# A change to a kernel

A Trainium2 kernel in Tile. Each change is traced through the code before it is run; then its result is given, and at the end why.

## The inputs

From the reference program:

~~~python
D_MODEL = 1024
BATCH = 1
SEQ = 256
DEPTH = 2
N_BRANCH = 4
HEAD_DIM = 64
BRANCH_WIDTH = D_MODEL // N_BRANCH
N_HEADS = BRANCH_WIDTH // HEAD_DIM
NORM_EPS = 1e-6
RW_DECAY_LORA = 64
RW_AAA_LORA = 64
RW_GATE_LORA = 128
RW_DECAY_SCALE = 0.606531
RW_LN_EPS = 64e-5
SB_BLOCK = 128
RET_CHUNK = 128
RET_GN_EPS = 1e-5
ROPE_BASE = 10000.0
CONV_WIDTH = 31
CONV_LN_EPS = 1e-5
D_FF = 2816
N_EXPERTS = 8
TOP_K = 2
D_FF_EXPERT = 1408
MOE_BLOCK = 256
RW_IN = 3 * BRANCH_WIDTH + RW_DECAY_LORA + RW_AAA_LORA + RW_GATE_LORA
SB_IN = 3 * BRANCH_WIDTH
RET_IN = 4 * BRANCH_WIDTH
CONV_IN = 2 * BRANCH_WIDTH
N_IN = RW_IN + SB_IN + RET_IN + CONV_IN
MIX_SPLITS = [RW_IN, RW_IN + SB_IN, RW_IN + SB_IN + RET_IN]
RW_SPLITS = [BRANCH_WIDTH, 2 * BRANCH_WIDTH, 3 * BRANCH_WIDTH,
             3 * BRANCH_WIDTH + RW_DECAY_LORA, 3 * BRANCH_WIDTH + RW_DECAY_LORA + RW_AAA_LORA]
N_A_LAYERS = DEPTH // 2
N_B_LAYERS = DEPTH - N_A_LAYERS
LRU_WIDTH = D_MODEL
LRU_HEADS = 8
def setup_inputs(seed=0):
    out = dict(first_inputs(seed))
    for name, value in second_inputs(seed + 1).items():
        if name != "x":
            out[name + "_2"] = value
    return out
def setup_inputs(seed=0):
    import zlib
    import numpy as np
    out = dict(_drawn_inputs(seed))
    spreads = {}
    factors = {'rw_k_k': 3.069,
     'rw_ln_b': 8.0,
     'conv_b': 4.878,
     'conv_ln_b': 8.0,
     'a_norm_2': 5.052,
     'a_gate_b_2': 8.0,
     'kv_norm_2': 8.0,
     'k_norm_2': 8.0,
     'cmp_pos_2': 28.139,
     'cmp_b1_2': 51.428,
     'cmp_b2_2': 37.368,
     'b_norm_2': 8.0,
     'b_gate_b_2': 64.0,
     'q_norm_2': 8.0,
     'f_norm_2': 3.169}
    for name, (base, spread) in spreads.items():
        noise = np.random.default_rng([zlib.crc32(name.encode()), seed]).standard_normal(out[name].shape)
        drawn = base * np.exp(spread * noise) if base else spread * noise
        out[name] = __import__('jax').numpy.asarray(drawn.astype(out[name].dtype))
    for name, factor in factors.items():
        out[name] = (out[name] * factor).astype(out[name].dtype)
    return out
~~~

## The kernel

This version passes the check below. Parts that the changes do not touch are left out, as marked.

~~~python
from contextlib import ExitStack
import numpy as np
import concourse.bass as bass
import concourse.tile as tile
from concourse import mybir
F32 = mybir.dt.float32
F32R = mybir.dt.float32r
BF16 = mybir.dt.bfloat16
I32 = mybir.dt.int32
U8 = mybir.dt.uint8
AF = mybir.ActivationFunctionType
ALU = mybir.AluOpType
AX = mybir.AxisListType
PSUM = bass.MemoryType.PSUM
RAW, NHL, SUB = 3, 3, 1024
SB = 4
P = 128
S = 256
D = 1024
KD = D // P
H = 4
HD = 64
C = 256
RWS = 0.606531
EPS = 1e-6
def _chunk_fm(w, cols, kgroups):
    out = []
    k = w.shape[0] // P
    wk = w.reshape(k, P, w.shape[1])
    for c in cols:
        k0 = 0
        for kg in kgroups:
            piece = wk[k0:k0 + kg][:, :, c]
            out.append(np.ascontiguousarray(piece.transpose(1, 0, 2)).reshape(P, -1))
            k0 += kg
    return out
QC = [np.arange(0, 512), np.arange(512, 792), np.arange(792, 1072)]
def _cols(n, c):
    return [np.arange(i, min(i + c, n)) for i in range(0, n, c)]
class Pack:
    def __init__(self):
        self.parts, self.at, self.n = [], {}, 0
    def add(self, name, a):
        a = np.asarray(a, np.float32)
        self.at[name] = (self.n, a.shape[1])
        self.parts.append(a)
        self.n += a.shape[1]
    def col(self, name, v):
        v = np.asarray(v)
        self.add(name, v.reshape(-1, P).T)
    def row(self, name, v):
        v = np.asarray(v).reshape(1, -1)
        self.add(name, np.broadcast_to(v, (P, v.shape[1])))
    def array(self):
        return np.ascontiguousarray(np.concatenate(self.parts, axis=1))
def _pad_rows(w, top, total=P):
    out = np.zeros((total, w.shape[1]), np.float32)
    out[top:top + w.shape[0]] = w
    return out
def consts():
    c = Pack()
# ... lines 62 to 81 left out
    c.add("dec", dec.reshape(P, H * S))
    return c
def masks():
    i = np.arange(P)
    c = {}
    c["su"] = i[:, None] < i[None, :]
    c["iu"] = i[:, None] <= i[None, :]
    for lev in range(7):
        b = 1 << lev
        r, q = i[:, None] // b, i[None, :] // b
        c[f"ml{lev}"] = (r % 2 == 1) & (q == r - 1)
        c[f"mu{lev}"] = (q % 2 == 1) & (r == q - 1)
    return c
def nsa_consts():
    c = {}
    half = HD // 2
    fr = np.power(np.float32(10000.0), -np.arange(half, dtype=np.float32) / half).astype(np.float32)
    def tab(pos):
        ang = pos.astype(np.float32)[:, None] * fr[None, :]
        co, si = np.cos(ang), np.sin(ang)
        return np.concatenate([co, co], axis=1), np.concatenate([-si, si], axis=1)
    co, si = tab(np.arange(S))
    c["cos"] = co.reshape(2, P, HD).transpose(1, 0, 2).reshape(P, 2 * HD)
# ... lines 105 to 115 left out
    c["mkB"] = np.concatenate([tri, zero, tri], axis=1)
    return c
def mix_cols():
    rw = np.arange(1024)
    sb = 1024 + np.arange(768)
    ret = 1792 + np.arange(1024)
    cv = 2816 + np.arange(512)
    fm = [rw[:512], rw[512:], cv, ret[:512], ret[768:]]
    tm = [sb[:512], np.concatenate([sb[512:], ret[512:768]])]
    return fm, tm
def layout(inp, phases):
    a = {}
    g = {k: np.asarray(v) for k, v in inp.items()}
    a["xT"] = np.ascontiguousarray(g["x"].reshape(S, KD, P).transpose(2, 1, 0)).reshape(P, KD * S)
    gv = Pack()
    mv = []
    for l in range(2):
        gv.col(f"norm_mix{l}", g["norm_mix"][l])
        gv.col(f"norm_ffn{l}", g["norm_ffn"][l])
        v = Pack()
        mv.append(v)
        for n in ("rw_mu", "rw_w0", "rw_a0", "rw_k_k", "rw_k_a", "rw_r_k", "rw_ln_w", "rw_ln_b", "ret_gn",
                  "conv_b", "conv_ln_w", "conv_ln_b"):
            v.col(n, g[n][l].reshape(-1))
        v.col("conv_dw", g["conv_dw"][l].reshape(-1))
        v.col("sbq", np.tile(g["sb_q_norm"][l], 2))
        v.col("sbk", np.tile(g["sb_k_norm"][l], 2))
        v.add("w2", _pad_rows(g["rw_w2"][l], 0))
        v.add("a2", _pad_rows(g["rw_a2"][l], 64))
        v.add("g2", g["rw_g2"][l])
    gv.col("a_norm", g["a_norm_2"][0])
    gv.col("kv_norm", g["kv_norm_2"])
    gv.col("b_norm", g["b_norm_2"][0])
    gv.col("f_norm0", g["f_norm_2"][0])
    gv.col("f_norm1", g["f_norm_2"][1])
    ev = Pack()
    ev.add("iota", np.broadcast_to(np.arange(P)[None, :], (P, P)))
    e = np.arange(8)
    ev.add("jlte", np.broadcast_to((e[None, :] < e[:, None]).reshape(1, 64), (P, 64)))
    ev.add("router", g["router"][0].reshape(KD, P, 8).transpose(1, 0, 2).reshape(P, 64))
    a["vec"] = gv.array()
    a["evec"] = ev.array()
    rv = Pack()
    rv.add("gw", g["a_gate_w_2"][0].transpose(2, 0, 1, 3).reshape(P, 2 * 8 * P))
    rv.col("gb", g["a_gate_b_2"][0].reshape(-1))
    rv.col("lam", g["a_lambda_2"][0])
    rv.col("cw", g["a_conv_w_2"][0].reshape(-1))
    rv.col("cb", g["a_conv_b_2"][0])
    a["rvec"] = rv.array()
    nv = Pack()
    for j in range(2):
        nv.row(f"b1{j}", g["cmp_b1_2"][j])
        nv.row(f"b2{j}", g["cmp_b2_2"][j])
        nv.add(f"pos{j}", g["cmp_pos_2"][j].reshape(16, P).T)
        nv.add(f"w2{j}", g["cmp_w2_2"][j].reshape(2, P, HD).transpose(1, 0, 2).reshape(P, 2 * HD))
    for j in range(3):
        nv.row(f"kg{j}", g["k_norm_2"][j])
    nv.row("qg", g["q_norm_2"][0])
    nv.row("gb", g["b_gate_b_2"][0])
    mk = Pack()
    for k, x in nsa_consts().items():
        (mk if k.startswith("mk") else nv).add(k, x)
    a["nvec"] = nv.array()
    a["nmsk"] = mk.array()
    for l in range(2):
        a[f"mvec{l}"] = mv[l].array()
    c = consts()
    a["cst"] = c.array()
    m = masks()
    a["msk"] = np.ascontiguousarray(np.concatenate([x for x in m.values()], axis=1).astype(np.float32))
    mat, o = {}, 0
    for k, x in m.items():
        mat[k] = (o, x.shape[1])
        o += x.shape[1]
    w = {}
    for l in range(2):
        fm, tm = mix_cols()
        w[f"w_in{l}"] = (_chunk_fm(g["w_in"][l], fm[:2], [4, 4]) + _chunk_fm(g["w_in"][l], tm, [4, 4])
                         + _chunk_fm(g["w_in"][l], fm[2:4], [4, 4]) + _chunk_fm(g["w_in"][l], fm[4:], [8]))
        for i in range(4):
            w[f"w_gate{l}{i}"] = _chunk_fm(g["w_gate"][l, i], _cols(D, 512), [4, 4])
            w[f"w_branch{l}{i}"] = _chunk_fm(g["w_branch"][l, i], [np.arange(D)], [2])
        w[f"w_out{l}"] = _chunk_fm(g["w_out"][l], _cols(D, 512), [4, 4])
    both = np.concatenate([g["ffn_w1"][0], g["ffn_w3"][0]], axis=1)
    w["ffn13"] = _chunk_fm(both, [np.concatenate([np.arange(i, i + 256), 2816 + np.arange(i, i + 256)])
                                  for i in range(0, 2816, 256)], [4, 4])
    w["ffn2"] = _chunk_fm(g["ffn_w2"][0], _cols(D, 256), [8, 8, 6])
    for i in range(2):
        fc = [np.concatenate([np.arange(j, j + 256), 2816 + np.arange(j, j + 256)]) for j in range(0, 2816, 256)]
        w[f"f13{i}"] = _chunk_fm(g["f_w_in_2"][i], fc, [4, 4])
        w[f"f2{i}"] = _chunk_fm(g["f_w_out_2"][i], _cols(D, 256), [8, 8, 6])
    w["a_in"] = _chunk_fm(g["a_w_in_2"][0], [np.arange(j, j + 512) for j in (1024, 1536, 0, 512)], [4, 4])
    w["a_out"] = _chunk_fm(g["a_w_out_2"][0], _cols(D, 512), [4, 4])
    kv = np.arange(1536).reshape(6, C)
    w["kv"] = _chunk_fm(g["kv_w_2"], [kv[[0, 1]].ravel(), kv[[2, 4]].ravel(), kv[[3, 5]].ravel()], [4, 4])
    w["b_in"] = _chunk_fm(g["b_w_in_2"][0], QC, [4, 4])
    w["b_out"] = _chunk_fm(g["b_w_out_2"][0], _cols(D, 512), [4, 4])
    for j in range(2):
        w[f"c1{j}"] = _chunk_fm(g["cmp_w1_2"][j], [np.arange(256)], [8, 8])
    for e in range(8):
        w1, w3 = g["moe_w1"][0, e], g["moe_w3"][0, e]
        pc = []
        for c_ in _cols(1408, 512):
            pc += _chunk_fm(w1, [c_], [4, 4]) + _chunk_fm(w3, [c_], [4, 4])
        w[f"m13{e}"] = pc
        w[f"m2{e}"] = _chunk_fm(g["moe_w2"][0, e], [np.arange(D)], [2, 2, 2, 2, 2, 1])
    for k, pieces in w.items():
        n = max(p.shape[1] for p in pieces)
        arr = np.zeros((len(pieces), P, n), np.float32)
        for j, p in enumerate(pieces):
            arr[j, :, :p.shape[1]] = p
        a["W" + k] = arr
    return a, dict(vec=gv.at, mvec=mv[0].at, evec=ev.at, rvec=rv.at, nvec=nv.at, cst=c.at, msk=mat)
class Prog:
    def __init__(self, ctx, tc, a, at):
        self.tc, self.nc, self.a, self.at = tc, tc.nc, a, at
        nc = self.nc
        self.cpool = ctx.enter_context(tc.tile_pool(name="cpool", bufs=1))
        self.ring = ctx.enter_context(tc.tile_pool(name="ring", bufs=1))
        self.act = ctx.enter_context(tc.tile_pool(name="act", bufs=1))
        self.pp = None
        self.ps = ctx.enter_context(tc.tile_pool(name="ps", bufs=1, space=PSUM))
        self.n = 0
        cst = a["cst"]
        self.cst = self.cpool.tile([P, cst.shape[1]], F32, name="cst")
        nc.scalar.dma_start(self.cst, cst)
        self.vec = self.cpool.tile([P, a["vec"].shape[1]], F32, name="vec")
        nc.gpsimd.dma_start(self.vec, a["vec"])
        self.pvec = None
        self.msk = self.cpool.tile([P, a["msk"].shape[1]], U8, name="msk")
        with tc.tile_pool(name="mtmp", bufs=1) as mp:
            m32 = mp.tile([P, a["msk"].shape[1]], F32, name="m32")
            nc.gpsimd.dma_start(m32, a["msk"])
            nc.gpsimd.tensor_copy(self.msk, m32)
        self.x = self.cpool.tile([P, KD, S], F32, name="x")
        nc.scalar.dma_start(self.x, a["xT"].rearrange("p (k t) -> p k t", k=KD))
        self.eps = {}
        for e in (1e-6, 1e-5, 64e-5):
            t = self.cpool.tile([P, 1], F32, name=f"eps{len(self.eps)}")
            nc.gpsimd.memset(t, e)
            self.eps[e] = t
    def c(self, name):
        o, n = self.at["cst"][name]
        return self.cst[:, o:o + n]
    def v(self, name, j=None):
        vec, at = (self.vec, self.at["vec"]) if name in self.at["vec"] else self.pvec
        o, n = at[name]
        return vec[:, o:o + n] if j is None else vec[:, o + j:o + j + 1]
    def phase_vec(self, ap, at):
        t = self.t([ap.shape[1]], "pvec", 1)
        self.nc.gpsimd.dma_start(t, ap)
        self.pvec = (t, self.at[at])
    def m(self, name):
        o, n = self.at["msk"][name]
        return self.msk[:, o:o + n]
    def nm(self, s):
        self.n += 1
        return f"{s}_{self.n}"
    def dbg(self, name, ap):
        if name in self.a:
            self.nc.sync.dma_start(self.a[name], ap)
    def bank(self, tag="lin"):
        return self.ps.tile([P, 512], F32, name=self.nm(tag), tag=tag, bufs=4)
    def t(self, shape, tag, bufs=2, dt=F32):
        return self.pp.tile([P] + list(shape), dt, name=self.nm(tag), tag=tag, bufs=bufs)
    def g(self, shape, tag, bufs=1, dt=F32):
        return self.act.tile([P] + list(shape), dt, name=self.nm(tag), tag=tag, bufs=bufs)
    def phase(self, name):
        prog = self
        class Phase:
            def __enter__(self):
                self.cm = prog.tc.tile_pool(name=prog.nm(name), bufs=1, reuse_waits="tile")
                prog.pp = self.cm.__enter__()
            def __exit__(self, *e):
                self.cm.__exit__(*e)
                prog.pp = None
        return Phase()
    def piece(self, ap, k, n):
        nc = self.nc
        raw = self.ring.tile([P, 2048], F32, name=self.nm("raw"), tag="raw", bufs=RAW)
        m = k * n
        nc.sync.dma_start(raw[:, :m], ap[:, :m])
        per = max(1, SUB // n)
        parts = []
        for k0 in range(0, k, per):
            kc = min(per, k - k0)
            hi = self.ring.tile([P, SUB], F32R, name=self.nm("whi"), tag="whi", bufs=NHL)
            lo = self.ring.tile([P, SUB], F32R, name=self.nm("wlo"), tag="wlo", bufs=NHL)
            src = raw[:, k0 * n:(k0 + kc) * n]
            with self.tc.high_priority():
                nc.scalar.copy(hi[:, :kc * n], src)
                nc.vector.tensor_sub(lo[:, :kc * n], src, hi[:, :kc * n].bitcast(F32))
            parts.append((k0, kc, hi[:, :kc * n].rearrange("p (k n) -> p k n", k=kc),
                          lo[:, :kc * n].rearrange("p (k n) -> p k n", k=kc)))
        return parts
    def fm(self, w, first, kgroups, nf, xhi, xlo, sink):
        nc = self.nc
        nk = sum(kgroups)
        parts = []
        k0 = 0
        for g, kg in enumerate(kgroups):
            parts += [(k0 + a, kc, hi, lo) for a, kc, hi, lo in self.piece(w[first + g], kg, nf * P)]
            k0 += kg
        banks = [self.bank() for _ in range((nf + 1) // 2)]
        for k0, kc, hi, lo in parts:
            last = k0 + kc == nk
            for f in range(nf):
                bank = banks[f // 2]
                o = bank[:, (f % 2) * S:(f % 2 + 1) * S]
                fs = slice(f * P, (f + 1) * P)
                end = last and (f % 2 == 1 or f == nf - 1)
                for k in range(kc):
                    kk = k0 + k
                    nc.tensor.matmul(o, hi[:, k, fs], xhi[:, kk, :], start=kk == 0 and f % 2 == 0, stop=False)
                    nc.tensor.matmul(o, hi[:, k, fs], xlo[:, kk, :], start=False, stop=False)
                    nc.tensor.matmul(o, lo[:, k, fs], xhi[:, kk, :], start=False, stop=end and k == kc - 1)
                if end:
                    sink(f // 2, bank.rearrange("p (f t) -> p f t", f=2))
    def tmaj(self, w, first, kgroups, n, xhi, xlo, mt, sink):
        nc = self.nc
        nk = sum(kgroups)
        parts = []
        k0 = 0
        for g, kg in enumerate(kgroups):
            parts += [(k0 + a, kc, hi, lo) for a, kc, hi, lo in self.piece(w[first + g], kg, n)]
            k0 += kg
        banks = [self.bank() for _ in range(mt)]
        for k0, kc, hi, lo in parts:
            last = k0 + kc == nk
            for t in range(mt):
                o = banks[t][:, :n]
                ts = slice(t * P, (t + 1) * P)
                for k in range(kc):
                    kk = k0 + k
                    nc.tensor.matmul(o, xhi[:, kk, ts], hi[:, k, :], start=kk == 0, stop=False)
                    nc.tensor.matmul(o, xhi[:, kk, ts], lo[:, k, :], start=False, stop=False)
                    nc.tensor.matmul(o, xlo[:, kk, ts], hi[:, k, :], start=False, stop=kk == nk - 1)
                if last:
                    sink(t, o)
    def gained(self, d, gain, hi, lo):
        self.nc.scalar.activation(hi[:, d], self.x[:, d], AF.Copy, scale=self.v(gain, d))
        self.nc.vector.scalar_tensor_tensor(lo[:, d], self.x[:, d], self.v(gain, d), hi[:, d].bitcast(F32),
                                            op0=ALU.mult, op1=ALU.subtract)
    def norm(self, gain, eps=EPS, want_row=True, want_col=False):
        nc = self.nc
        if gain:
            hi = self.g([KD, S], "xhi", 1, F32R)
            lo = self.g([KD, S], "xlo", 1, F32R)
        else:
            hi = lo = None
        acc = self.g([2, S], "nacc", 1)
        for j in range(KD // 2):
            sl = slice(2 * j, 2 * j + 2)
            if j == 0:
                nc.scalar.activation(acc, self.x[:, sl], AF.Square)
            else:
                sq = self.g([2, S], "nsq", 1)
                nc.scalar.activation(sq, self.x[:, sl], AF.Square)
                nc.vector.tensor_add(acc, acc, sq)
            if gain:
                for d in (2 * j, 2 * j + 1):
                    self.gained(d, gain, hi, lo)
        rb = col = None
        if want_row:
            pb = self.bank("mx")
            nc.tensor.matmul(pb[:, :S], self.c("ones"), acc[:, 0], start=True, stop=False)
            nc.tensor.matmul(pb[:, :S], self.c("ones"), acc[:, 1], start=False, stop=True)
            rb = self.g([S], "rstd", 2)
            self.rnorm(rb, pb[:, :S], 1.0 / D, eps)
        if want_col:
            pc = self.bank("mx")
            for t in range(2):
                for f in range(2):
                    nc.tensor.matmul(pc[:, t:t + 1], acc[:, f, t * P:(t + 1) * P], self.c("ones")[:, 0:1],
                                     start=f == 0, stop=f == 1)
            col = self.g([2], "rcol", 2)
            self.rnorm(col, pc[:, :2], 1.0 / D, eps)
        return hi, lo, rb, col
    def bc(self, ap, n, axis=1):
        return ap.unsqueeze(axis).to_broadcast([ap.shape[0], n, ap.shape[1]]) if axis == 1 else None
    def scaled(self, out, bank, rb):
        self.nc.vector.tensor_tensor(out, bank, self.bc(rb, 2), op=ALU.mult)
    def resid(self, j, bank):
        sl = slice(2 * j, 2 * j + 2)
        self.nc.vector.tensor_add(self.x[:, sl], self.x[:, sl], bank)
    def ffn(self, gain, w13, w2):
        nc = self.nc
        xhi, xlo, rb, _ = self.norm(gain)
# ... lines 404 to 407 left out
            def sink(b, bank, c=c):
                if b == 0:
                    self.sa = self.t([2, S], "fa", 2)
                    self.scaled(self.sa, bank, rb)
                    nc.scalar.activation(self.sa, self.sa, AF.Silu)
                else:
                    fb = self.t([2, S], "fb", 2)
                    self.scaled(fb, bank, rb)
                    nc.vector.tensor_mul(fb, fb, self.sa)
                    sl = slice(2 * c, 2 * c + 2)
                    nc.scalar.copy(ghi[:, sl], fb)
                    nc.vector.tensor_sub(glo[:, sl], fb, ghi[:, sl].bitcast(F32))
# ... lines 420 to 422 left out
    def rows_bc(self, ap, shape):
        return ap.to_broadcast(shape)
    def transpose(self, out, in_):
        self.nc.tensor.transpose(out, in_, self.c("ident"))
    def rnorm(self, out, ps, scale, eps, shape=None):
        self.nc.scalar.activation(out, ps, AF.Sqrt, scale=scale, bias=self.eps[eps])
        self.nc.vector.reciprocal(out, out)
    def head_norm(self, y, tag, eps):
        nc = self.nc
        mp = self.bank("mx").rearrange("p (f t) -> p f t", f=2)
        nc.tensor.matmul(mp, self.c("bmean"), y, start=True, stop=True)
        nc.vector.tensor_sub(y, y, mp)
        bufs = {"rp": 2, "s": SB}[tag]
        sq = self.t([2, S], tag, bufs)
# ... lines 437 to 442 left out
    def split(self, hi, lo, src):
        self.nc.scalar.copy(hi, src)
        self.nc.vector.tensor_sub(lo, src, hi.bitcast(F32))
    def rwkv(self, l, X, y):
        nc = self.nc
        m, v, c = self.m, self.v, self.c
        T = lambda shape=(2, S), tag="rp", bufs=1, dt=F32: self.t(list(shape), tag, 2 if tag == "rp" else bufs, dt)
        CH = 2
# ... lines 451 to 463 left out
        cx = T([2, CH, P + 1], "r3")
        nc.gpsimd.memset(cx[:, :, :, 0:1], 0.0)
        for f in range(2):
            for ch in range(CH):
# ... lines 468 to 499 left out
        for hf in range(2):
            nc.gpsimd.memset(ar[(1 - hf) * HD:(2 - hf) * HD, hf], 0.0)
        kkc = kk.rearrange("p f (c t) -> p f c t", c=CH)
        for hf in range(2):
# ... lines 504 to 526 left out
        def within(dst, src, ch, i, mask):
            pb = self.bank("mx").rearrange("p (h n) -> p h n", h=H)
            for f in range(2):
                for hf in range(2):
                    nc.tensor.matmul(pb[:, 2 * f + hf], src[:, f, ch * P:(ch + 1) * P], ar[:, hf, f, ch, i],
                                     start=True, stop=True)
            nc.gpsimd.memset(dst, 0.0)
            nc.vector.copy_predicated(dst, self.bc(m(mask), H), pb)
            return dst
        tb, rv, N, M = [], [], [], []
        for ch in range(CH):
# ... lines 538 to 543 left out
            n_, m_ = T([H, P], ("rwA", "rwB")[ch]), T([H, P], ("r2", "r3")[ch])
            nc.gpsimd.tensor_copy(n_, self.bc(c("ident"), H))
            nc.gpsimd.tensor_copy(m_, self.bc(c("ident"), H))
            nc.vector.copy_predicated(n_, self.bc(m("mu0"), H), tb[ch])
            nc.vector.copy_predicated(m_, self.bc(m("ml0"), H), pb)
# ... lines 549 to 627 left out
    def attend(self, at0, at1, vt, off):
        nc = self.nc
        po = self.bank("mx").rearrange("p (f t) -> p f t", f=2)
        for f in range(2):
            for sb in range(2):
                for hf in range(2):
# ... lines 634 to 638 left out
                    else:
                        nc.tensor.matmul(o[:, P:], vt[:, 1, d], at1[:, h], start=False, stop=True)
        return po
    def scores(self, kz, q):
        nc = self.nc
        z = [self.bank("mx").rearrange("p (h t) -> p h t", h=2) for _ in range(2)]
        z1 = self.bank("mx").rearrange("p (h t) -> p h t", h=H)
        for f in range(2):
            for hf in range(2):
                nc.tensor.matmul(z[f][:, hf], kz[:, hf, f, 0:P], q[:, f], start=hf == 0, stop=hf == 1)
        for f in range(2):
            for hf in range(2):
                nc.tensor.matmul(z1[:, 2 * f + hf], kz[:, hf, f, P:], q[:, f, P:],
                                 start=f + hf == 0, stop=f + hf == 2)
        return z, z1
    def stick(self, l, qk, vt, y):
        nc = self.nc
        v, c = self.v, self.c
        T = lambda shape=(2, S), tag="s", bufs=SB, dt=F32: self.t(list(shape), tag, bufs, dt)
# ... lines 658 to 704 left out
        for a_ in (at0[:, :, 0:P], at1):
            nc.gpsimd.affine_select(a_, a_, pattern=[[0, H], [1, P]], compare_op=ALU.is_gt, fill=0.0, base=0,
                                    channel_multiplier=-1)
        po = self.attend(at0, at1, vt, 0)
        nc.scalar.copy(y, po)
    def retention(self, l, pr, gt, vt, y):
        nc = self.nc
        v, c = self.v, self.c
        T = lambda shape=(2, S), tag="s", bufs=SB, dt=F32: self.t(list(shape), tag, bufs, dt)
# ... lines 714 to 739 left out
    def conv(self, l, u, y):
        nc = self.nc
        v, c = self.v, self.c
        T = lambda shape=(2, S), tag="s", bufs=SB, dt=F32: self.t(list(shape), tag, bufs, dt)
        for f in range(2):
            for k in range(31):
# ... lines 746 to 748 left out
                else:
                    nc.vector.scalar_tensor_tensor(y[:, f], u[:, f, k:k + S], w, y[:, f], op0=ALU.mult, op1=ALU.add)
        mp = self.bank("mx")
        for f in range(2):
            nc.tensor.matmul(mp[:, 0:S], c("cmean"), y[:, f], start=f == 0, stop=f == 1)
        nc.vector.tensor_sub(y, y, self.bc(mp[:, 0:S], 2))
        sq = T()
        nc.scalar.activation(sq, y, AF.Square)
        vp = self.bank("mx")
        for f in range(2):
            nc.tensor.matmul(vp[:, 0:S], c("cmean"), sq[:, f], start=f == 0, stop=f == 1)
        rs = T([S], "cvrs", 1)
        self.rnorm(rs, vp[:, 0:S], 1.0, 1e-5)
        nc.vector.tensor_mul(y, y, self.bc(rs, 2))
        for f in range(2):
            nc.scalar.activation(y[:, f], y[:, f], AF.Silu, scale=v("conv_ln_w", f), bias=v("conv_ln_b", f))
    def mix(self, l):
        nc = self.nc
        v = self.v
        a = self.a
        T = lambda shape=(2, S), tag="s", bufs=SB, dt=F32: self.t(list(shape), tag, bufs, dt)
        xhi, xlo, rb, rc = self.norm(f"norm_mix{l}", want_col=True)
        w = a[f"Ww_in{l}"]
        self.phase_vec(a[f"mvec{l}"], "mvec")
        self.kz = T([2, 2, S], "kz", 1)
        for hf in range(2):
            nc.gpsimd.memset(self.kz[(1 - hf) * HD:(2 - hf) * HD, hf], 0.0)
        X = [T(tag=t, bufs=1) for t in ("rwXr", "rwA", "rwXv", "rwB")]
        om = T([8], "rwom", 1)
        nc.vector.tensor_scalar(om, v("rw_mu"), -1.0, 1.0, op0=ALU.mult, op1=ALU.add)
        for ch in range(2):
            def sink(b, bank, ch=ch):
                pt = T([2, S + 1], "rp", 2)
                x = X[2 * ch + b]
                nc.gpsimd.memset(pt[:, :, 0:1], 0.0)
                self.scaled(pt[:, :, 1:], bank, rb)
                for f in range(2):
                    ft = 4 * ch + 2 * b + f
                    nc.scalar.activation(x[:, f], pt[:, f, 1:], AF.Copy, scale=om[:, ft:ft + 1])
                    nc.vector.scalar_tensor_tensor(x[:, f], pt[:, f, 0:S], v("rw_mu", ft), x[:, f],
                                                   op0=ALU.mult, op1=ALU.add)
            self.fm(w, 2 * ch, [4, 4], 4, xhi, xlo, sink)
        br = [T(tag=f"br{i}", bufs=1) for i in range(4)]
        self.rwkv(l, X, br[0])
        qk, vt = T([2, 512], "qk", 1), T([2, 512], "vtok", 1)
        for ch in range(2):
            def sink(t, o, ch=ch):
                nc.scalar.activation((qk, vt)[ch][:, t], o, AF.Copy, scale=rc[:, t:t + 1])
            self.tmaj(w, 4 + 2 * ch, [4, 4], 512, xhi, xlo, 2, sink)
        u = T([2, 30 + S], "cvu", 1)
        nc.gpsimd.memset(u[:, :, 0:30], 0.0)
        def sink(b, bank):
            if b == 0:
                self.scaled(u[:, :, 30:], bank, rb)
            else:
                t = T()
                self.scaled(t, bank, rb)
                nc.scalar.activation(t, t, AF.Sigmoid)
                nc.vector.tensor_mul(u[:, :, 30:], u[:, :, 30:], t)
        self.fm(w, 8, [4, 4], 4, xhi, xlo, sink)
        pr = T([4, S], "retp", 1)
        self.fm(w, 10, [4, 4], 4, xhi, xlo, lambda b, bank: self.scaled(pr[:, 2 * b:2 * b + 2], bank, rb))
        gt = T(tag="gt", bufs=1)
        def sink(b, bank):
            self.scaled(gt, bank, rb)
            nc.scalar.activation(gt, gt, AF.Silu)
        self.fm(w, 12, [8], 2, xhi, xlo, sink)
        self.stick(l, qk, vt, br[1])
        self.retention(l, pr, gt, vt, br[2])
        self.conv(l, u, br[3])
        acc = T([KD, S], "macc", 1)
        sg = {}
        def gate(i):
            sg[i] = [acc[:, 0:4], acc[:, 4:8]] if i == 1 else [T([4, S], "gate", 2) for _ in range(2)]
            for ch in range(2):
                def sink(b, bank):
                    o = sg[i][ch][:, 2 * b:2 * b + 2]
                    self.scaled(o, bank, rb)
                    nc.scalar.activation(o, o, AF.Sigmoid)
                self.fm(a[f"Ww_gate{l}{i}"], 2 * ch, [4, 4], 4, xhi, xlo, sink)
        def branch(i):
            self.dbg(f"dbg_br{i}", br[i].rearrange("p f t -> p (f t)"))
            bhi, blo = T(tag="brh", bufs=1, dt=F32R), T(tag="brl", bufs=1, dt=F32R)
            self.split(bhi, blo, br[i])
            def sink(b, bank):
                o = sg[i][b // 2][:, 2 * (b % 2):2 * (b % 2) + 2]
                nc.vector.tensor_mul(o, o, bank)
                if i != 1:
                    sl = slice(2 * b, 2 * b + 2)
                    nc.vector.tensor_add(acc[:, sl], acc[:, sl], o)
            self.fm(a[f"Ww_branch{l}{i}"], 0, [2], 8, bhi, blo, sink)
        gate(1)
        gate(2)
        branch(1)
        branch(2)
        gate(3)
        branch(3)
        gate(0)
        branch(0)
        mhi, mlo = self.g([KD, S], "xhi", 1, F32R), self.g([KD, S], "xlo", 1, F32R)
        for b in range(4):
            sl = slice(2 * b, 2 * b + 2)
            self.split(mhi[:, sl], mlo[:, sl], acc[:, sl])
        for ch in range(2):
            self.fm(a[f"Ww_out{l}"], 2 * ch, [4, 4], 4, mhi, mlo, lambda b, bank: self.resid(2 * ch + b, bank))
    def moe(self):
        nc, c, v, a = self.nc, self.c, self.v, self.a
        T = lambda shape, tag, bufs=1, dt=F32: self.t(list(shape), tag, bufs, dt)
        self.phase_vec(a["evec"], "evec")
        _, _, _, rc = self.norm(None, want_row=False, want_col=True)
        xg = T([KD, S], "xg")
        for d in range(KD):
            nc.scalar.activation(xg[:, d], self.x[:, d], AF.Copy, scale=v("norm_ffn1", d))
        pl = self.bank("mx")
        for k in range(KD):
            nc.tensor.matmul(pl[0:8, 0:S], v("router")[:, 8 * k:8 * k + 8], xg[:, k], start=k == 0, stop=k == KD - 1)
        lt = T([S], "lt")
        nc.vector.tensor_copy(lt[0:8], pl[0:8, 0:S])
        L = T([2, 8], "lg")
        for tb in range(2):
            pt = self.bank("mx")
            nc.tensor.transpose(pt[:, 0:8], lt[0:8, tb * P:(tb + 1) * P], c("ident")[0:8, 0:8])
            nc.vector.tensor_scalar(L[:, tb], pt[:, 0:8], rc[:, tb:tb + 1], None, op0=ALU.mult)
        gt, eq = T([2, 8, 8], "gt"), T([2, 8, 8], "eq")
        sel, gate, mx = T([2, 8], "sel"), T([2, 8], "gate"), T([2, 1], "mx1")
        for tb in range(2):
            lj = L[:, tb].unsqueeze(1).to_broadcast([P, 8, 8])
            le = L[:, tb].unsqueeze(2).to_broadcast([P, 8, 8])
            nc.vector.tensor_tensor(gt[:, tb], lj, le, op=ALU.is_gt)
            nc.vector.tensor_tensor(eq[:, tb], lj, le, op=ALU.is_equal)
            nc.vector.tensor_mul(eq[:, tb], eq[:, tb], v("jlte").rearrange("p (e j) -> p e j", e=8))
        nc.vector.tensor_add(gt, gt, eq)
        nc.vector.tensor_reduce(sel, gt, axis=AX.X, op=ALU.add)
        nc.vector.tensor_scalar(sel, sel, 2.0, None, op0=ALU.is_lt)
        nc.vector.tensor_reduce(mx, L, axis=AX.X, op=ALU.max)
        nc.vector.tensor_tensor(gate, L, mx.to_broadcast([P, 2, 8]), op=ALU.subtract)
        nc.scalar.activation(gate, gate, AF.Exp)
        nc.vector.tensor_mul(gate, gate, sel)
        nc.vector.tensor_reduce(mx, gate, axis=AX.X, op=ALU.add)
        nc.vector.reciprocal(mx, mx)
        nc.vector.tensor_tensor(gate, gate, mx.to_broadcast([P, 2, 8]), op=ALU.mult)
        pp = self.bank("mx")
        nc.tensor.matmul(pp[:, 0:8], c("strictT"), sel[:, 0], start=True, stop=True)
        nc.tensor.matmul(pp[:, 8:16], c("strictT"), sel[:, 1], start=True, stop=False)
        nc.tensor.matmul(pp[:, 8:16], c("ones"), sel[:, 0], start=False, stop=True)
        pos = T([2, 8], "pos")
        nc.vector.tensor_scalar(pos, pp[:, 0:16].rearrange("p (t e) -> p t e", t=2), 1.0, None, op0=ALU.add)
        nc.vector.tensor_mul(pos, pos, sel)
        nc.vector.tensor_scalar(pos, pos, -1.0, None, op0=ALU.add)
        pcn = self.bank("mx")
        nc.tensor.matmul(pcn[:, 0:8], c("ones"), sel[:, 0], start=True, stop=False)
        nc.tensor.matmul(pcn[:, 0:8], c("ones"), sel[:, 1], start=False, stop=True)
        most = T([1], "most")
        nc.vector.tensor_reduce(most, pcn[:, 0:8], axis=AX.X, op=ALU.max)
        mosti = T([1], "mosti", 1, I32)
        nc.vector.tensor_copy(mosti, most)
        hhi, hlo = T([2, D], "hhi", 1, F32R), T([2, D], "hlo", 1, F32R)
        for tb in range(2):
            for q in range(2):
                pt = self.bank("mx")
                for d in range(4):
                    self.transpose(pt[:, d * P:(d + 1) * P], xg[:, 4 * q + d, tb * P:(tb + 1) * P])
                sl = slice(512 * q, 512 * (q + 1))
                nc.scalar.activation(hhi[:, tb, sl], pt, AF.Copy, scale=rc[:, tb:tb + 1])
                nc.vector.scalar_tensor_tensor(hlo[:, tb, sl], pt, rc[:, tb:tb + 1], hhi[:, tb, sl].bitcast(F32),
                                               op0=ALU.mult, op1=ALU.subtract)
        def experts(base):
            ps = pos
            if base:
                ps = T([2, 8], "pos2")
                nc.vector.tensor_scalar(ps, pos, float(-base), None, op0=ALU.add)
            G = T([2, 8, P], "G", 1, F32R)
            GT = T([8, S], "GT", 1, F32R)
            gs = T([8], "gs")
            for e in range(8):
                for tb in range(2):
                    nc.vector.tensor_scalar(G[:, tb, e], v("iota"), ps[:, tb, e:e + 1], None, op0=ALU.is_equal)
            pg = self.bank("mx")
            for e in range(8):
                for tb in range(2):
                    nc.tensor.matmul(pg[:, e:e + 1], G[:, tb, e].bitcast(F32), gate[:, tb, e:e + 1],
                                     start=tb == 0, stop=tb == 1)
            nc.vector.tensor_copy(gs, pg[:, 0:8])
            for e2 in range(4):
                pt = self.bank("mx").rearrange("p (e t) -> p e t", e=2)
                for i in range(2):
                    for tb in range(2):
                        self.transpose(pt[:, i, tb * P:(tb + 1) * P], G[:, tb, 2 * e2 + i].bitcast(F32))
                nc.scalar.copy(GT[:, 2 * e2:2 * e2 + 2], pt)
            for e2 in range(4):
                ehi, elo = T([KD, 2, P], "ehi", 1, F32R), T([KD, 2, P], "elo", 1, F32R)
                for src, dst, eng in ((hhi, ehi, nc.scalar.copy), (hlo, elo, nc.vector.tensor_copy)):
                    for d2 in range(4):
                        pt = self.bank("mx").rearrange("p (d n) -> p d n", d=2)
                        for i in range(2):
                            d = 2 * d2 + i
                            for tb in range(2):
                                nc.tensor.matmul(pt[:, i], src[:, tb, d * P:(d + 1) * P],
                                                 G[:, tb, 2 * e2:2 * e2 + 2].rearrange("p e n -> p (e n)"),
                                                 start=tb == 0, stop=tb == 1)
                        eng(dst[:, 2 * d2:2 * d2 + 2].rearrange("p d e n -> p d (e n)"), pt)
                for i in range(2):
                    self.expert(2 * e2 + i, ehi[:, :, i], elo[:, :, i], gs, GT)
        experts(0)
        reg = nc.values_load(mosti[0:1, 0:1], min_val=0, max_val=S)
        with self.tc.If(reg > P):
            experts(P)
    def expert(self, e, ehi, elo, gs, GT):
        nc = self.nc
        T = lambda shape, tag, bufs=1, dt=F32: self.t(list(shape), tag, bufs, dt)
        w13, w2 = self.a[f"Wm13{e}"], self.a[f"Wm2{e}"]
        ghi, glo = T([11, P], "ghi", 2, F32R), T([11, P], "glo", 2, F32R)
        for ci, n in enumerate((512, 512, 384)):
            sa = T([512], "sa", 2)
            def sink_a(t, o):
                nc.scalar.activation(sa[:, :n], o, AF.Silu)
            def sink_b(t, o):
                nc.vector.tensor_mul(sa[:, :n], sa[:, :n], o)
                pt = self.bank("mx")
                for j in range(n // P):
                    self.transpose(pt[:, j * P:(j + 1) * P], sa[:, j * P:(j + 1) * P])
                sl = slice(4 * ci, 4 * ci + n // P)
                pv = pt[:, :n].rearrange("p (j s) -> p j s", s=P)
                nc.scalar.copy(ghi[:, sl], pv)
                nc.vector.tensor_sub(glo[:, sl], pv, ghi[:, sl].bitcast(F32))
# ... lines 974 to 998 left out
    def recurrent(self):
        nc, c, v, a = self.nc, self.c, self.v, self.a
        T = lambda shape=(2, S), tag="t512", bufs=4, dt=F32: self.t(list(shape), tag, bufs, dt)
# ... lines 1002 to 1004 left out
        def rates():
            nc.scalar.activation(u, v("lam"), AF.Abs)
            nc.scalar.activation(u, u, AF.Exp, scale=-1.0)
            nc.scalar.activation(u, u, AF.Ln, bias=1.0)
            nc.vector.tensor_scalar(sc, v("lam"), -1.0, 0.0, op0=ALU.mult, op1=ALU.max)
            nc.vector.tensor_add(u, u, sc)
            nc.vector.tensor_scalar(sc, u, -8.0, None, op0=ALU.mult)
            nc.vector.tensor_scalar(nsc, u, 8.0, None, op0=ALU.mult)
        xs, gis, als, ths = {}, {}, {}, {}
        def sink(j, bank):
            xp = T([2, 3 + S], "xp", 2)
            nc.gpsimd.memset(xp[:, :, 0:3], 0.0)
            self.scaled(xp[:, :, 3:], bank, rb)
            if j == 0:
# ... lines 1019 to 1034 left out
            nc.vector.tensor_mul(gis[j], gis[j], x)
            return last
        for ch in range(2):
            last = []
            self.fm(a["Wa_in"], 2 * ch, [4, 4], 4, xhi, xlo, lambda b, bank: last.append(sink(2 * ch + b, bank)))
        ys = {}
        def sink2(j, bank):
            ys[j] = T(tag=f"y{j}", bufs=1)
            self.scaled(ys[j], bank, rb)
        for ch in range(2):
            self.fm(a["Wa_in"], 4 + 2 * ch, [4, 4], 4, xhi, xlo, lambda b, bank: sink2(2 * ch + b, bank))
        with self.tc.issue_after(last[-1].ins):
            for j in range(4):
                for f in range(2):
# ... lines 1049 to 1051 left out
                nc.vector.scalar_tensor_tensor(ths[j], xs[j], 1.0, ths[j], op0=ALU.add, op1=ALU.mult)
        with self.tc.issue_after(ex.ins):
            for j in range(4):
                sq = nc.scalar.activation(ths[j], ths[j], AF.Sqrt)
                nc.vector.tensor_mul(ths[j], ths[j], gis[j])
                for f in range(2):
                    nc.vector.tensor_tensor_scan(xs[j][:, f], als[j][:, f], ths[j][:, f], 0.0,
                                                 op0=ALU.mult, op1=ALU.add)
        yhi, ylo = T([KD, S], "rhi", 1, F32R), T([KD, S], "rlo", 1, F32R)
        with self.tc.issue_after(sq.ins):
            for j in range(4):
                sl = slice(2 * j, 2 * j + 2)
# ... lines 1064 to 1068 left out
    def rope_tm(self, out, x, A, B):
        nc = self.nc
        n = x.shape[1]
        hd = HD // 2
        t = self.t([n, HD], "rope", 1)
        nc.vector.tensor_tensor(t[:, :, 0:hd], x[:, :, hd:], self.bc(B[:, 0:hd], n), op=ALU.mult)
        nc.vector.tensor_tensor(t[:, :, hd:], x[:, :, 0:hd], self.bc(B[:, hd:], n), op=ALU.mult)
        nc.vector.tensor_tensor(out, x, self.bc(A, n), op=ALU.mult)
        nc.vector.tensor_add(out, out, t)
    def tables(self, g, co, si, tag, n):
        nc = self.nc
        hd = HD // 2
        A, B = self.t([n, HD], tag + "A", 1), self.t([n, HD], tag + "B", 1)
        co = co.rearrange("p (n d) -> p n d", n=n)
        si = si.rearrange("p (n d) -> p n d", n=n)
        nc.vector.tensor_tensor(A, co, self.bc(g, n), op=ALU.mult)
        nc.vector.tensor_tensor(B[:, :, 0:hd], si[:, :, 0:hd], self.bc(g[:, hd:], n), op=ALU.mult)
        nc.vector.tensor_tensor(B[:, :, hd:], si[:, :, hd:], self.bc(g[:, 0:hd], n), op=ALU.mult)
        return A, B
    def nsa(self):
        nc, c, v, a = self.nc, self.c, self.v, self.a
        T = lambda shape=(2, S), tag="t512", bufs=2, dt=F32: self.t(list(shape), tag, bufs, dt)
# ... lines 1091 to 1093 left out
        for i in range(2):
            m32 = T([400])
            nc.gpsimd.dma_start(m32, a["nmsk"][:, 400 * i:400 * i + 400])
            nc.vector.tensor_copy(mkb[:, 400 * i:400 * i + 400], m32)
        idb = T([P], "idb", 1, BF16)
        nc.vector.tensor_copy(idb, c("ident"))
        qA, qB = self.tables(v("qg"), v("cos"), v("sin"), "q", 2)
        kz = T([4, 2, 528], "kz", 1)
        for hf in range(2):
            nc.gpsimd.memset(kz[(1 - hf) * HD:(2 - hf) * HD, :, hf], 0.0)
        vz = T([4, 4, HD], "vz", 1)
        nc.gpsimd.memset(vz, 0.0)
        t2 = T([2, 4, S], "qT", 1)
        nc.gpsimd.memset(t2[64:128, :, :, S - 1:], 0.0)
        kv = T([2, 512], "q", 1)
        self.tmaj(a["Wkv"], 0, [4, 4], 512, xhi, xlo, 2,
# ... lines 1110 to 1121 left out
        for ch in range(2):
            def sink(t, o):
                nc.scalar.activation((kt, vt)[ch][:, t], o, AF.Copy, scale=rc[:, t:t + 1])
            self.tmaj(a["Wkv"], 2 + 2 * ch, [4, 4], 512, xhi, xlo, 2, sink)
        bhi, blo = T([KD, S], "bxhi", 1, F32R), T([KD, S], "bxlo", 1, F32R)
        for d in range(KD):
            self.gained(d, "b_norm", bhi, blo)
        q = T([2, 1072], "q", 1)
        def qlin(ch):
            cols = QC[ch]
            def sink(t, o):
                nc.scalar.copy(q[:, t, cols[0]:cols[-1] + 1], o)
            self.tmaj(a["Wb_in"], 2 * ch, [4, 4], len(cols), bhi, blo, 2, sink)
        def compress(j):
            chi, clo = self.g([16, P], "xhi", 1, F32R), self.g([16, P], "xlo", 1, F32R)
            tv = t2[:, j].rearrange("p g (c o e) -> p o e g c", o=8, e=2)
            for hb in range(2):
                n = 15
                bt = T([8, 4, 32], "bt", 1)
                nc.gpsimd.memset(bt[:, :, :, 15:], 0.0)
                src = tv[:, :, 0, :, hb:hb + n]
                pos = v(f"pos{j}")[:, 8 * hb:8 * hb + 8]
# ... lines 1144 to 1149 left out
            def sink(t, o):
                nc.vector.tensor_add(hid, o, v(f"b1{j}"))
                nc.scalar.activation(hid, hid, AF.Gelu_apprx_tanh)
# ... lines 1153 to 1206 left out
        gt = T([2, 48], "gt", 1)
        qT = T([KD, S], "qT", 1)
        def qstat(hb):
            h8 = slice(8 * hb, 8 * hb + 8)
            for tb in range(2):
                sq = T([512])
                nc.scalar.activation(sq, q[:, tb, 512 * hb:512 * hb + 512], AF.Square, scale=rc[:, tb:tb + 1])
                nc.vector.tensor_reduce(qs[:, tb, h8], sq.rearrange("p (h d) -> p h d", d=HD), axis=AX.X, op=ALU.add)
            self.rnorm(qs[:, :, h8], qs[:, :, h8], 1.0 / HD, EPS)
            for tb in range(2):
                nc.vector.tensor_scalar(qs[:, tb, h8], qs[:, tb, h8], rc[:, tb:tb + 1], HD ** -0.5,
                                        op0=ALU.mult, op1=ALU.mult)
            nc.vector.tensor_scalar(nqs[:, :, h8], qs[:, :, h8], -1.0, None, op0=ALU.mult)
        def qprep(hb):
            for tb in range(2):
                qr = T([8, HD], "qr", 2)
                self.rope_tm(qr, q[:, tb, 512 * hb:512 * hb + 512].rearrange("p (h d) -> p h d", d=HD),
                             qA[:, tb], qB[:, tb])
                pt = self.bank("mx").rearrange("p (f t) -> p f t", f=4)
                for f in range(4):
                    self.transpose(pt[:, f], qr[:, 2 * f:2 * f + 2].rearrange("p h d -> p (h d)"))
                nc.scalar.copy(qT[:, 4 * hb:4 * hb + 4, tb * P:(tb + 1) * P], pt)
# ... lines 1229 to 1237 left out
        gt4 = gt.rearrange("p t (b h) -> p t b h", b=3)
        ohi, olo = self.g([KD, S], "xhi", 1, F32R), self.g([KD, S], "xlo", 1, F32R)
        qstat(0)
        for g in range(4):
# ... lines 1242 to 1245 left out
            pc = T([2, 4, 32], "pc", 2)
            nc.gpsimd.memset(pc[:, :, :, 16:], 0.0)
            pTs = []
            po = self.bank("mx").rearrange("p (f t) -> p f t", f=2)
# ... lines 1250 to 1314 left out
def program(tc, a, at, phases):
    nc = tc.nc
    with ExitStack() as ctx:
        p = Prog(ctx, tc, a, at)
        for ph in phases:
            with p.phase(ph):
                if ph.startswith("mix"):
                    p.mix(int(ph[3]))
# ... lines 1323 to 1332 left out
        for j in range(4):
            sl = slice(2 * j, 2 * j + 2)
            nc.sync.dma_start(a["out"].rearrange("p (k t) -> p k t", k=KD)[:, sl], p.x[:, sl])
ALL = ("mix0", "ffn", "mix1", "moe", "rec", "f0", "nsa", "f1")
def kernel(**inputs):
    import concourse.bacc as _bacc
    from concourse.bass_utils import run_bass_kernel_spmd as _run
    nc = _bacc.Bacc("TRN2", target_bir_lowering=False, num_devices=1)
    arrays, at = layout(inputs, ALL)
    a = {}
    for name, x in arrays.items():
        a[name] = nc.dram_tensor(name, x.shape, mybir.dt.from_np(x.dtype), kind="ExternalInput").ap()
    a["out"] = nc.dram_tensor("out", (P, KD * S), F32, kind="ExternalOutput").ap()
    with tile.TileContext(nc) as tc:
        program(tc, a, at, ALL)
    r = _run(nc, [arrays], core_ids=[0])
    out = np.asarray(r.results[0]["out"]).reshape(P, KD, S)
    return np.ascontiguousarray(out.transpose(2, 1, 0)).reshape(1, S, D)
~~~

## The check

Each version is built for the chip and then run in the instruction-level simulator with its race detector on. The run must end, and the outputs must be finite and agree with the reference within bounds. A version can fail by a data race, a semaphore race, a deadlock, NaN or inf, wrong values, a read of memory that it has not written, or a refusal by the build. The simulator fills memory that was never written with NaN and refuses most reads of bytes that still belong to an earlier tile. Tile gives a tile its slot at its first write; tiles of one tag take their slots in the order in which the code first writes them, while other ready work may be reordered; a deadlock over slots is found when the kernel is built. The race detector takes semaphore waits and drains, with what follows from them, as order. Queue order serves between TensorE's matmuls and transposes, except in the row-tile case below; on another engine it does not order a compute instruction's write after an earlier compute instruction's read, whatever the distance. It also counts as data races, when nothing orders them, two engines on one PSUM bank and 32-partition quadrant, reads included; two matmuls from different row tiles of one tiling mode into one bank and quadrant; and two Pool instructions in which different Q7 cores both read or both write the same 16 partitions, the cores being counted from each operand's start partition. A wait on an engine's compute instruction covers its earlier compute instructions. Most reads of SBUF or PSUM bytes last written under another tensor's name are refused, padding included.

## Change 1, to the kernel above

~~~diff
--- before.py
+++ after.py
@@ -236,24 +236,30 @@
         self.pp = None
         self.ps = ctx.enter_context(tc.tile_pool(name="ps", bufs=1, space=PSUM))
         self.n = 0
-        cst = a["cst"]
-        self.cst = self.cpool.tile([P, cst.shape[1]], F32, name="cst")
-        nc.scalar.dma_start(self.cst, cst)
+        self.x = self.cpool.tile([P, KD, S], F32, name="x")
+        xT = a["xT"].rearrange("p (k t) -> p k t", k=KD)
+        for j in range(4):
+            nc.sync.dma_start(self.x[:, 2 * j:2 * j + 2], xT[:, 2 * j:2 * j + 2])
         self.vec = self.cpool.tile([P, a["vec"].shape[1]], F32, name="vec")
-        nc.gpsimd.dma_start(self.vec, a["vec"])
+        nc.scalar.dma_start(self.vec, a["vec"])
+        self.cst = self.cpool.tile([P, a["cst"].shape[1]], F32, name="cst")
+        self.msk = self.cpool.tile([P, a["msk"].shape[1]], U8, name="msk")
         self.pvec = None
-        self.msk = self.cpool.tile([P, a["msk"].shape[1]], U8, name="msk")
-        with tc.tile_pool(name="mtmp", bufs=1) as mp:
-            m32 = mp.tile([P, a["msk"].shape[1]], F32, name="m32")
-            nc.gpsimd.dma_start(m32, a["msk"])
-            nc.gpsimd.tensor_copy(self.msk, m32)
-        self.x = self.cpool.tile([P, KD, S], F32, name="x")
-        nc.scalar.dma_start(self.x, a["xT"].rearrange("p (k t) -> p k t", k=KD))
+        self.pieces = 0
+        nc.scalar.dma_start(self.cst[:, 0:2 * P], a["cst"][:, 0:2 * P])
         self.eps = {}
         for e in (1e-6, 1e-5, 64e-5):
             t = self.cpool.tile([P, 1], F32, name=f"eps{len(self.eps)}")
             nc.gpsimd.memset(t, e)
             self.eps[e] = t
+    def late(self):
+        nc, a = self.nc, self.a
+        nc.sync.dma_start(self.cst[:, 2 * P:], a["cst"][:, 2 * P:])
+        n = a["msk"].shape[1] // 2
+        for i in range(2):
+            m32 = self.ring.tile([P, 2048], F32, name=self.nm("raw"), tag="raw", bufs=RAW)
+            nc.sync.dma_start(m32[:, 0:n], a["msk"][:, n * i:n * i + n])
+            nc.gpsimd.tensor_copy(self.msk[:, n * i:n * i + n], m32[:, 0:n])
     def c(self, name):
         o, n = self.at["cst"][name]
         return self.cst[:, o:o + n]
@@ -292,6 +298,9 @@
         return Phase()
     def piece(self, ap, k, n):
         nc = self.nc
+        self.pieces += 1
+        if self.pieces == 5:
+            self.late()
         raw = self.ring.tile([P, 2048], F32, name=self.nm("raw"), tag="raw", bufs=RAW)
         m = k * n
         nc.sync.dma_start(raw[:, :m], ap[:, :m])
~~~

### Trace

1. The hunks, in order.
- Hunk 1a: `x` loads by four `nc.sync` DMAs of two k-rows each. `vec` moves from `nc.gpsimd` to `nc.scalar`. `cst` and `msk` are still declared in `cpool`. Only `cst[:, 0:2 * P]` loads at the start. Pool `mtmp` goes. `self.pieces = 0` is added.
- Hunk 1b: new `late()` loads `cst[:, 256:]`, then two mask halves into tiles of tag `raw` (`bufs=RAW`, 3), each copied by GpSimd into `msk` (U8).
- Hunk 2: `piece` counts its calls and runs `late()` at the fifth, before its own `raw` tile.
- No PSUM bank or explicit semaphore is touched.

2. The load of `x`. For j = 0 to 3 the rows are 0:2, 2:4, 4:6, 6:8, which covers KD = 8. Each piece is [128, 2, 256] fp32, 2 KiB contiguous per partition on both sides, with the same dtype. The first readers are `nc.scalar.activation(acc, self.x[:, sl], AF.Square)` and `gained`, traced after the DMAs. The Trainium skill, "DMA: Bandwidth & Descriptors", states that completion is not in issue order per issuing engine, so the order comes from the waits that Tile generates from access history. All writes precede all reads in trace order, and the destinations are disjoint.

3. The load of `vec` on the scalar queue. Both sides are fp32, so no cast is asked of the hardware generator. Its first reader is `self.v(gain, d)` in `gained`, traced later.

4. When does `late()` fire? `ALL` begins with `mix0`. In `mix`:
- `for ch in range(2)` calls `self.fm(w, 2 * ch, [4, 4], 4, ...)`, two pieces each: counts 1, 2 for ch 0 and 3, 4 for ch 1.
- Then `self.rwkv(l, X, br[0])` is traced.
- Then `self.tmaj(w, 4 + 2 * ch, [4, 4], 512, ...)` makes count 5.

The layout agrees with this. `w_in` holds four pieces from `fm[:2]`, and the `tm` pieces start at index 4. All of indices 0 to 12 are consumed by printed lines of `mix`. So `late()` is traced after `rwkv` of layer 0, unless an unprinted line of `rwkv` calls `piece`. Much of `rwkv` is left out. The printed weights for it, `w2`, `a2` and `g2`, are in `mvec`, loaded by `phase_vec` and not by `piece`, and `layout` builds no other array for it.

5. Who writes `msk` before its first read? Before the change it was `nc.gpsimd.tensor_copy(self.msk, m32)` in the constructor. After it the only writer is the copy in `late()`. The printed readers in `rwkv` are:
- `nc.vector.copy_predicated(dst, self.bc(m(mask), H), pb)` in `within`
- `nc.vector.copy_predicated(n_, self.bc(m("mu0"), H), tb[ch])`
- `nc.vector.copy_predicated(m_, self.bc(m("ml0"), H), pb)`

The order in `masks()` is su, iu, ml0, mu0 and so on, 128 columns each, so `ml0` is columns 256:384 and `mu0` is 384:512. At count 4 none of these bytes has a writer. Tile takes dependencies from trace order, so these reads come before the write in `late()`. The copy then becomes a write after those reads and is held behind them. No schedule lets the masks arrive first.

6. What does such a read meet? `msk` is declared in the constructor, read with no earlier write, and written later. A slot is given at the first write, so the readers name a tile with no writer yet. There are three ways this can show:
- The tile has an address and the simulator meets bytes never written under the name `msk`. This is a read of unwritten memory.
- The builder stops on a read before any write.
- The readers wait for a slot that only the later copy obtains, while the copy waits for them, which is a cycle found at build.

The Trainium skill does not say which. The printed lines establish the read without a writer.

7. The tail of `cst`. Columns 0:256 hold two blocks of width 128. The body of `consts` is left out, so which names lie there is not shown. Readers traced before count 5 include `self.c("ones")` in `norm` and `c("ident")` in `rwkv`; `head_norm`, whose `bufs` has an entry `"rp"`, the tag of `rwkv`, reads `self.c("bmean")`. If these are three blocks of 128 columns, one lies beyond column 256, and `rwkv` reads it before `nc.sync.dma_start(self.cst[:, 2 * P:], ...)`. Here the tile already has its slot from the early DMA. Such a read returns the NaN fill, or is refused as unwritten. The call of `head_norm` is unprinted, so this ranks as possible only. If `ones` lay in the tail the fault would come already in `norm`, which cannot be settled from the printed code.

8. Sizes in `late()`. There are 2 + 2·7 = 16 masks, 2048 columns, so n = 1024. i = 0 covers 0:1024 and i = 1 covers 1024:2048. `m32[:, 0:1024]` fits in [128, 2048], and only the written part is read. The DMA is fp32 to fp32 on `nc.sync`. The cast to U8 is done by GpSimd between SBUF tiles, with no PSUM operand.

9. The two GpSimd copies as neighbours. Both span 128 partitions from partition 0, so each Q7 core reads and writes its own 16 partitions in both. So the Pool rule is not triggered; the column ranges are disjoint and the sources are different tiles, so the two share no bytes either.

10. Slots of tag `raw`. The write order is p1 to p4, mask 0, mask 1, p5. Mask 0, mask 1 and p5 need the slots of p2, p3 and p4, and p6 can take that of p5; the release of mask 0 waits for its copy, which waits for the `rwkv` readers. `rwkv` depends on X, made from p1 to p4 alone, and on no piece from 5 on. The ring therefore has two of its three slots held until the mask copies, but has no cycle of its own. The `tmaj` banks use tag `lin` and `rwkv` uses `mx`, so PSUM slots do not couple them.

11. The removed block. `mtmp` held 8 KiB per partition. Its release waits go with it, together with the read-after-write edge from the mask copy to the readers in `rwkv`, which is the loss found in step 5. Layer 1, `stick`, `retention`, `moe` and `nsa` are traced after count 5 and see both tiles complete.

12. Weighing. Steps 2, 3, 8, 9 and 10 close. Step 5 is certain on every schedule: `rwkv` in `mix0` reads `msk` four pieces in, and the only write comes at the fifth. Step 7 may add a read of the unloaded `cst` tail in the same phase. A pass would need a `piece` call in the unprinted part of `rwkv`, for which no weight array exists. The forecast is a failure on a read of never-written memory in `rwkv`. A refusal or slot cycle at build is the next most likely form, and NaN from the `cst` tail comes after that.

Verdict before the run: it reads memory that it has not written, or goes out of bounds (chance of passing: 4 in 100).

### Result

The version read memory that it had not written, or went out of bounds.

~~~text
RuntimeError: Attempt to read data for sbuf tensor cst_74 (id: 8) accessed memory that's uninitialized
~~~

## Trying a fix

Step 7 names this fault: `cst_74` (id 8) is `self.cst`, likely its tail from column 256, read in `rwkv`. Step 5's masks lack their writer too. Both need `late()` traced before `rwkv`; the fourth `piece` is the last call before it, so the deferral stays.

~~~diff
--- before.py
+++ after.py
@@ -300,5 +300,5 @@
         nc = self.nc
         self.pieces += 1
-        if self.pieces == 5:
+        if self.pieces == 4:
             self.late()
         raw = self.ring.tile([P, 2048], F32, name=self.nm("raw"), tag="raw", bufs=RAW)
~~~

With count 4, the `cst` tail and both mask halves have writers before `rwkv` is traced, so Tile makes its readers wait. The order in tag `raw` becomes p1, p2, p3, mask 0, mask 1, p4; mask 0 needs only p1 released and its copy no longer waits for `rwkv`. No tile is added. The main risk is the left-out body of `consts`: if `ones` lies beyond column 256, `norm` still reads it before any piece. Chance of passing: 88 in 100.

The patched version passed the check.

The run confirms that tracing `late()` at the fourth piece gives every read of `cst` and `msk` in the check a writer; the patched version was not run on a chip. It is a cure and gives up one piece of deferral: the late loads now precede piece 4. That `rwkv` reads the tail rests on left-out lines. With a phase list starting at `moe`, `c("strictT")` is read before any piece, a fault if it lies in the tail.

## Why change 1 failed

By the code, Tile draws dependencies from trace order, so a read traced before its writer gets no wait on it, and the later load is held behind the read. The original kernel protected these lines by writing all of `cst` and `msk` in the constructor. The passing run places the refused read in `rwkv`: between the patched trigger and the old one, only piece 4, the matmuls and sink of the second `fm`, and `rwkv` are traced, and the first two read nothing from `cst`. A chip would be harmed too (not run), since by the code it would compute on whatever SBUF held in those columns.

The trace in hindsight. Step 4 decided it, with its count of the pieces before `rwkv`. The trace led with `msk` (step 5) and held the `cst` tail as "possible only" (step 7), while the run stopped on `cst`. Step 7 left open "returns the NaN fill, or is refused", and the second held, so the NaN that step 12 ranked last did not come. The result settles step 6's doubt: the build neither refused the kernel nor found a slot cycle. The `msk` read was not run to a report. Step 7's worry about `ones` in `norm` is closed too: the patched version still reads it before any piece, and it passed. Steps 4 and 7 rested on left-out lines of `rwkv` and `consts`.

To carry over. When a constant load is deferred to a call counter, count the calls by hand up to the trigger and check every tile, or tail of a partly loaded tile, that code traced before that point reads. Tile orders a read only after writes traced before it.
